# A change to a kernel

A Trainium2 kernel in Tile for eight cores. Each change is traced through the code before it is run; then its result is given, and at the end why.

## The inputs

From the reference program:

~~~python
D_MODEL = 1024
BATCH = 1
SEQ = 512
DEPTH = 2
N_MEM = 256
EPS = 1e-6
HEAD_DIM = 128
RET_HEADS = D_MODEL // (2 * HEAD_DIM)
RET_DK = HEAD_DIM
RET_DV = HEAD_DIM
RET_CHUNK = 128
ROPE_BASE = 10000.0
HG_HEADS = D_MODEL // (2 * HEAD_DIM)
HG_DK = HEAD_DIM
HG_DV = HEAD_DIM
HG_CHUNK = 64
F_FLOOR = 1e-6
DSA_HEADS = D_MODEL // HEAD_DIM
DSA_HD = HEAD_DIM
DSA_BRANCHES = ((128, 1), (512, 4), (2048, 16))
DSA_BLOCK = 128
REL_BUCKETS = 32
REL_MAX_DIST = 2048
XA_HEADS = 4
XA_HD = D_MODEL // XA_HEADS
D_FF = ((8 * D_MODEL // 3 + 127) // 128) * 128
CONV_W = 3
N_EVEN = (DEPTH + 1) // 2
N_ODD = DEPTH // 2
EV_SIZES = (RET_HEADS * RET_DK, RET_HEADS * RET_DK, RET_HEADS * RET_DV, RET_HEADS * RET_DV,
            HG_HEADS * HG_DK, HG_HEADS * HG_DK, HG_HEADS * HG_DV, HG_HEADS * HG_DV)
EV_IN = sum(EV_SIZES)
EV_OUT = RET_HEADS * RET_DV + HG_HEADS * HG_DV
OD_IN = 3 * DSA_HEADS * DSA_HD
OD_OUT = DSA_HEADS * DSA_HD
~~~

The reference program's inputs, by name, type and shape, before any split over the cores:

~~~text
x: bfloat16 [1, 512, 1024]
mem: bfloat16 [1, 256, 1024]
mix_norm_g: bfloat16 [2, 1024]
ev_w_in: bfloat16 [1, 1024, 4096]
ev_ret_norm_g: bfloat16 [1, 4, 128]
ev_hg_norm_g: bfloat16 [1, 4, 128]
hg_lb_logits: bfloat16 [3, 512]
ev_w_out: bfloat16 [1, 1024, 1024]
od_w_in: bfloat16 [1, 1024, 3072]
od_q_norm_g: bfloat16 [1, 128]
od_k_norm_g: bfloat16 [1, 128]
rel_bias: bfloat16 [32, 8]
od_w_out: bfloat16 [1, 1024, 1024]
xa_norm_g: bfloat16 [2, 1024]
xa_mem_norm_g: bfloat16 [2, 1024]
xa_w_q: bfloat16 [2, 1024, 1024]
xa_w_kv: bfloat16 [2, 1024, 2048]
xa_q_norm_g: bfloat16 [2, 256]
xa_k_norm_g: bfloat16 [2, 256]
xa_w_o: bfloat16 [2, 1024, 1024]
ffn_norm_g: bfloat16 [2, 1024]
ffn_w_in: bfloat16 [2, 1024, 5632]
ffn_conv_w: bfloat16 [2, 3, 2816]
ffn_conv_b: bfloat16 [2, 2816]
ffn_w_out: bfloat16 [2, 2816, 1024]
~~~

## The kernel

This version passes the check below. Parts that the changes do not touch are left out, as marked.

~~~python
import contextlib
import math
import numpy as np
import ml_dtypes
import concourse.bass as bass
from concourse import mybir
BF = mybir.dt.bfloat16
F32 = mybir.dt.float32
H16 = mybir.dt.float16
U8 = mybir.dt.uint8
AF = mybir.ActivationFunctionType
OP = mybir.AluOpType
AX = mybir.AxisListType
GRP = [list(range(8))]
EPS = 1e-6
PARTS = ((0, 3), (3, 6), (6, 8))
PIECES = ((0, 2), (2, 4), (4, 8))
HTAG = {(0, 2): "hA", (2, 4): "hB", (4, 8): "hC", (0, 3): "hC", (3, 6): "hA", (6, 8): "hB"}
ALL = ("core_a", "core_b", "hbm")
LNEXP = "natural_log_exp_and_others"
GELU = "gelu_apprx_tanh_and_others"
def input_shard_spec():
    return {
        "ffn_w_out": (None, ALL, None),
        "ffn_conv_w": (None, None, ALL),
        "ffn_conv_b": (None, ALL),
        "rel_bias": (None, ALL),
    }
def _level_mats():
    t = np.arange(128)
    src, dst = t[:, None], t[None, :]
    mats = [(src > dst), (src <= dst)]
    for h in (64, 32, 16, 8):
        ref = (dst // (2 * h)) * 2 * h + h - 1
        first = dst <= ref
        mats.append(np.where(first, (src > dst) & (src <= ref), (src > ref) & (src <= dst)))
    c = (dst // 8) * 8 + 3
    mats.append(np.where(dst >= c, ((src > c) & (src <= dst)).astype(float), -((src > dst) & (src <= c)).astype(float)))
    mats.append(np.ones((128, 128)))
    return np.concatenate([m.astype(np.float32) for m in mats], axis=1)
def _masks():
    t = np.arange(128)
    s, q = t[:, None], t[None, :]
    out = []
    for h in (64, 32, 16, 8):
        same = (s // (2 * h)) == (q // (2 * h))
        out.append(same & ((s // h) % 2 == 0) & ((q // h) % 2 == 1))
    out.append(((s // 8) == (q // 8)) & (q >= s))
    full = np.stack([m.astype(np.uint8) for m in out[2:]], axis=1).reshape(128, 3, 4, 32)
    return np.stack([full[p, :, p // 32, :] for p in range(128)]).reshape(128, 96)
def _consts():
    bf = ml_dtypes.bfloat16
# ... lines 53 to 58 left out
    half = 64
    inv = (1.0 / (np.float32(10000.0) ** (np.arange(half, dtype=np.float32) / half))).astype(np.float32)
    ang = np.arange(512, dtype=np.float32)[None, :] * inv[:, None]
    cos = np.concatenate([np.cos(ang), np.cos(ang)], 0)
    sin = np.concatenate([np.sin(ang), np.sin(ang)], 0)
# ... lines 64 to 88 left out
    oh = oh[:, ::-1].copy().astype(bf)
    return cbf, typ, cen, pc, oh
class _InOrder:
    def __init__(self, tc, eng):
        self.tc, self.eng = tc, eng
    def __getattr__(self, name):
        fn = getattr(self.eng, name)
        def call(*a, **k):
            return self.tc.keep_in_program_order(fn(*a, **k))
        return call
def kernel(tc, ins, outs):
    nc = tc.nc
    V, S, P, T, Q = nc.vector, nc.scalar, nc.gpsimd, nc.tensor, nc.sync
# ... lines 102 to 108 left out
    bias_d = nc.dram_tensor("bias_scratch", [128, 640], H16)
# ... lines 110 to 119 left out
    ):
        def ps(shape, dt=F32):
            return psp.tile(shape, dt, name="psb", tag="psb")
# ... lines 123 to 125 left out
        def preload(name):
            tc.keep_in_program_order(S.preload_act_table_set(name))
        cb = cst.tile([128, 11 * 128], BF, name="cb")
        Q.dma_start(out=cb[:, 0:384], in_=cbf_d[:, 0:384])
        ident, ones, rotm = cb[:, 0:128], cb[:, 128:256], cb[:, 256:384]
        lm = lambda i, n=1: cb[:, 384 + 128 * i : 384 + 128 * (i + n)]
        xf = act.tile([128, 4, 1024], BF, name="xf", tag="C8")
        gpa = cst.tile([128, 128], BF, name="gpa")
        V.memset(gpa[:], 0.0)
        gpb = cst.tile([32, 128], BF, name="gpb")
        V.memset(gpb[:], 0.0)
        gp = cst.tile([128, 128], BF, name="gp")
# ... lines 138 to 145 left out
        evw = wts.tile([128, 8, 4, 128], BF, name="evw", tag="mixw")
        def load_evw(g):
            Q.dma_start(
                out=evw[:, :, g, :],
                in_=ins["ev_w_in"][0].rearrange("(k p) c -> p k c", p=128)[:, :, bass.ds((pid // 4) * 2048 + g * 512 + head4, 128)],
            )
# ... lines 152 to 156 left out
        pc = cst.tile([128, 4], F32, name="pc")
        Q.dma_start(out=pc[:], in_=pc_d[bass.ds(pid, 1), :, :].rearrange("o p c -> (o p) c"))
        isret, ishg, gamma, kscale = (pc[:, i : i + 1] for i in range(4))
        memi = act.tile([128, 1024], BF, name="memi", tag="m4")
        Q.dma_start(out=memi[:], in_=ins["mem"][0][bass.ds((pid % 2) * 128, 128), :])
        load_evw(2)
        cs = cst.tile([128, 2, 512], F32, name="cs")
# ... lines 164 to 166 left out
        def load_kv(l):
            t = act.tile([128, 8, 2, 256], BF, name="kvw%d" % l, tag="B8" if l else "kvw0")
            for j in range(2):
                load(t[:, :, j, :], ins["xa_w_kv"][l].rearrange("(k p) c -> p k c", p=128)[:, :, bass.ds((pid // 2) * 256 + 1024 * j, 256)])
            return t
        chain = []
        def load1(out, in_):
            ld = Q.dma_start(out=out, in_=in_)
            tc.add_manual_dep(ld.ins, chain[-2].ins.name, mybir.DependencyInfo(mybir.DependencyClass.Sync, mybir.DependencyReason.DATA), reason="pace")
        def load(out, in_, after=None):
            ld = Q.dma_start(out=out, in_=in_)
            prev = after if after is not None else (chain[-2] if len(chain) > 1 else None)
            if prev is not None:
                tc.add_manual_dep(ld.ins, prev.ins.name, mybir.DependencyInfo(mybir.DependencyClass.Sync, mybir.DependencyReason.DATA), reason="pace")
            chain.append(ld)
            return ld
        kvw0 = load_kv(0)
        cen = cst.tile([128, 128], F32, name="cen")
        load1(cen[:], cen_d[bass.ds(pid // 4, 1), :, :].rearrange("o p c -> (o p) c"))
        msk = cst.tile([128, 3, 32], U8, name="msk")
        load1(msk[:], msk_d[:, :].rearrange("p (a b) -> p a b", a=3))
        mx_t = act.tile([128, 4096], BF, name="mx_t", tag="C8")
        mT0 = mx_t[:, 0:2048].rearrange("p (j k m) -> p j k m", j=2, k=8)
        mT1 = per.tile([128, 8, 128], H16, name="mT1")
        xin = mx_t[0:64, 3072:4096]
        load1(xin, ins["x"][0][bass.ds(pid * 64, 64), :])
        epsc = cst.tile([128, 1], F32, name="epsc")
        V.memset(epsc[:], EPS)
        onec = cst.tile([128, 1], F32, name="onec")
        V.memset(onec[:], 1.0)
        onesf = cst.tile([128, 128], F32, name="onesf")
        P.memset(onesf[:], 1.0)
        identf = cst.tile([128, 128], F32, name="identf")
        P.tensor_copy(identf[:], ident)
        identh = cst.tile([128, 128], H16, name="identh")
        P.tensor_copy(identh[:], ident)
        rotf = cst.tile([128, 128], F32, name="rotf")
        P.tensor_copy(rotf[:], rotm)
        def load_sq(src, nm, after=None):
            t = wts.tile([128, 8, 1024], BF, name=nm, tag=nm)
            for j in range(2):
                load(t[:, 4 * j : 4 * j + 4, :], src[512 * j : 512 * j + 512, :].rearrange("(k p) c -> p k c", p=128), after)
            return t
        def load_ffn(l, after=None):
            wi = wts.tile([128, 8, 2, 352], BF, name="ffi", tag="ffi")
            for j in range(2):
                load(wi[:, :, j, :], ins["ffn_w_in"][l].rearrange("(k p) c -> p k c", p=128)[:, :, bass.ds(pid * 352 + 2816 * j, 352)], after)
            wo = wts.tile([128, 3, 1024], BF, name="ffo", tag="ffo")
            load(wo[:, 0:2, :], ins["ffn_w_out"][l, 0:256, :].rearrange("(k p) c -> p k c", p=128), after)
            load(wo[0:96, 2, :], ins["ffn_w_out"][l, 256:352, :], after)
            return wi, wo
        wout0 = load_sq(ins["ev_w_out"][0], "wout")
        wq0 = load_sq(ins["xa_w_q"][0], "wq")
        FT = ((0, 128), (128, 128), (256, 96))
# ... lines 221 to 227 left out
        oh = cst.tile([34, 640], BF, name="oh")
        load1(oh[:], oh_d[:, :])
        rb = cst.tile([32, 1], BF, name="rb")
        load1(rb[:], ins["rel_bias"][:, :])
        ffw0 = load_ffn(0)
        def exchange(dst, src, **kw):
            with tc.collective(replica_groups=GRP, shared_outs=[dst], sems=1) as cc:
                (r,) = cc.sems
                inc = cc.remote_dma_broadcast_einops(dst, src, remote_sem=r, **kw)
                cc.wait_inc(r, inc, acquire=[dst])
        def exchange_all(pairs, **kw):
            with tc.collective(replica_groups=GRP, shared_outs=[d for d, _ in pairs], sems=len(pairs)) as cc:
                incs = [cc.remote_dma_broadcast_einops(d, s_, remote_sem=r, **kw) for (d, s_), r in zip(pairs, cc.sems)]
                for (d, _), r, inc in zip(pairs, cc.sems, incs):
                    cc.wait_inc(r, inc, acquire=[d])
        def gather(dst, src):
            exchange(dst, src, repeat="R p f -> S p R f")
        def alltoall(dst, src):
            exchange(dst, src, rearrange="R p S f -> S p R f")
        GA = cst.tile([128, 128], F32, name="GA")
# ... lines 248 to 250 left out
        G = cst.tile([128, 128], F32, name="G")
        gcol = lambda base, l: G[:, base + 8 * l : base + 8 * l + 8]
        def rstd(out, psrc, n, eps_ap=None):
            if out.dtype == F32:
                t = out
            else:
                t = tmp.tile(list(out.shape), F32, name="lnv", tag="lnv", bufs=1)[:]
            S.activation(t, psrc, AF.Ln, bias=epsc[0 : out.shape[0], :], scale=1.0 / n)
            S.activation(out, t, AF.Exp, scale=-0.5)
        def stats(sq, T=T):
            pss = ps([128, 64])
            for k in range(8):
                T.matmul(pss[:], lhsT=ones, rhs=sq[:, k, :], start=k == 0, stop=k == 7)
            lv = tmp.tile([128, 64], F32, name="lv", tag="lv")
            rs = tmp.tile([128, 64], F32, name="rs", tag="rs")
            inv = tmp.tile([128, 64], F32, name="inv", tag="inv")
            S.activation(lv[:], pss[:], AF.Ln, bias=epsc[:], scale=1.0 / 1024)
            S.activation(rs[:], lv[:], AF.Exp, scale=-0.5)
            S.activation(inv[:], lv[:], AF.Exp, scale=0.5)
            return rs, inv
        class Norm:
            def __init__(self, g, pieces=PIECES, e2=False):
                self.g, self.pieces, self.e2 = g, pieces, e2
            def start(self, prev):
                self.prev = prev
                self.grs = tmp.tile([128, 8, 64], F32, name="grs", tag="a5", bufs=1)
                P.tensor_mul(self.grs[:], self.g.unsqueeze(2).to_broadcast([128, 8, 64]), prev[0][:].unsqueeze(1).to_broadcast([128, 8, 64]))
                self.h = tmp.tile([128, 8, 64], H16, name="h", tag="a3")
                self.sq = tmp.tile([128, 8, 64], BF, name="sq", tag="a1")
            def half(self, a, b):
                c = slice(a, b)
                V.tensor_mul(self.h[:, c, :], xT[:, c, :], self.grs[:, c, :])
                S.activation(self.sq[:, c, :], xT[:, c, :], AF.Square)
            def finish(self, T=T):
                self.st = stats(self.sq, T)
                return self.st
            def alloc(self):
                self.hts = [act.tile([128, b - a, 8, 64], H16, name="hT%d" % a, tag=HTAG[a, b], bufs=1) for a, b in self.pieces]
                self.n = 96 if self.e2 else 64
                self.rb = act.tile([128, 8, self.n], F32, name="rb", tag="rbc")
                self.dsts = [t[:] for t in self.hts] + [self.rb[:]]
                self.incs = {}
                return self.dsts
            def pay(self):
                rs, inv = self.finish()
                pay = self.payload = tmp.tile([128, self.n], F32, name="pay", tag="pay", bufs=1)
                V.tensor_mul(pay[:, 0:64], rs[:], self.prev[1][:])
                if self.e2:
                    iv = tmp.tile([128, 64], F32, name="iv", tag="iv", bufs=1)
                    V.tensor_mul(iv[:], inv[:], self.prev[0][:])
                    V.scalar_tensor_tensor(pay[:, 64:96].bitcast(BF), iv[:], 128 * EPS, iv[:], OP.mult, OP.mult)
            def send(self, cc, sems, i):
                if i < len(self.pieces):
                    a, b = self.pieces[i]
                    src, pat = self.h[:, a:b, :], "R p k t -> S p k R t"
                else:
                    src, pat = self.payload[:], "R p f -> S p R f"
                self.incs[i] = cc.remote_dma_broadcast_einops(self.dsts[i], src, remote_sem=sems[i], repeat=pat)
            def wait(self, cc, sems, i):
                cc.wait_inc(sems[i], self.incs[i], acquire=[self.dsts[i]])
            def last(self, cc, sems):
                m = len(self.pieces)
                self.wait(cc, sems, 0)
                self.send(cc, sems, m)
                for i in range(1, m + 1):
                    self.wait(cc, sems, i)
            def gather(self):
                dsts = self.alloc()
                self.pay()
                with tc.collective(replica_groups=GRP, shared_outs=dsts, sems=len(dsts)) as cc:
                    for i in range(len(self.pieces)):
                        self.send(cc, cc.sems, i)
                    self.last(cc, cc.sems)
            def hk(self, k):
                for t, (a, b) in zip(self.hts, self.pieces):
                    if a <= k < b:
                        return t[:, k - a]
        xT = per.tile([128, 8, 64], F32, name="xT")
        def warm(h, w, n):
            for _ in range(n):
                pw = ps([64, 512])
                T.matmul(pw[:, 0:352], lhsT=h, rhs=w, start=True, stop=True)
        ss = act.tile([128, 4], F32, name="ss")
        for i in range(4):
            jk = tmp.tile([128, 1024], BF, name="jk", tag="b1")
# ... lines 336 to 339 left out
        rtok = act.tile([128, 4], F32, name="rtok")
        rstd(rtok[:], ss[:], 1024)
        dg4 = tmp.tile([128, 4, 128], F32, name="dg4", tag="b2")
        P.tensor_mul(dg4[:], identf[:].unsqueeze(1).to_broadcast([128, 4, 128]), rtok[:].unsqueeze(2).to_broadcast([128, 4, 128]))
        hx = act.tile([128, 2, 8, 512], BF, name="hx", tag="hx")
# ... lines 345 to 351 left out
        def finish_dsts():
            for i, (a, b) in enumerate(PARTS):
                fins.append(act.tile([64, 8, (b - a) * 128], BF, name="fin%d" % i, tag=("A8", "B8", "m4")[i]))
            return [f[:] for f in fins]
        def finish_tail(cc, sems, total):
            own, incs = [], []
            def add(a, b, p):
                xo = act.tile([128, b - a, 64], BF, name="xo%d" % a)
                V.tensor_add(xo[:], xT[:, a:b, :], p[:])
                return xo
            def turn(xo):
                n = xo.shape[1]
                pt = ps([64, n, 128], BF)
                for k in range(n):
                    TI.transpose(pt[:, k, :], xo[:, k, :], ident)
                own.append(act.tile([64, n * 128], BF, name="own%d" % len(own)))
                S.copy(own[-1][:], pt[:].rearrange("p a b -> p (a b)"))
            def send(i):
                incs.append(cc.remote_dma_broadcast_einops(fins[i][:], own[i][:], remote_sem=sems[i], repeat="R p f -> S p R f"))
            turn(add(*total(0)))
            x1 = add(*total(1))
            send(0)
            x2 = add(*total(2))
            turn(x1)
            turn(x2)
            send(1)
            send(2)
            for i, (a, b) in enumerate(PARTS):
                cc.wait_inc(sems[i], incs[i], acquire=[fins[i][:]])
                (Q if i % 2 else S).dma_start(
                    out=outs[0][0][:, 128 * a : 128 * b].rearrange("(r t) d -> t r d", r=8),
                    in_=fins[i][:],
                )
        last_mm = [None]
        def proj_tok(w, hT):
            p = ps([128, 4, 128])
            for i in range(4):
                for k in range(8):
                    T.matmul(p[:, i, :], lhsT=hT(k)[:, 2 * i : 2 * i + 2, :].rearrange('p r t -> p (r t)'), rhs=w(k), start=k == 0, stop=k == 7)
            return p
        def proj_x(w):
            p = ps([128, 512])
            for k in range(8):
                for j in range(2):
                    T.matmul(p[:], lhsT=w(k), rhs=hx[:, j, k, :], start=k == 0 and j == 0, stop=k == 7 and j == 1)
            return p
        V0, S0, T0 = V, S, T
        V, S, T = (_InOrder(tc, e) for e in (V0, S0, T0))
        pk = ps([128, 512])
        def k_mm(ks):
            for k in ks:
                for j in range(2):
                    T.matmul(pk[:], lhsT=evw[:, k, 1, :], rhs=hx[:, j, k, :], start=k == 0 and j == 0, stop=k == 7 and j == 1)
# ... lines 405 to 411 left out
        rbt = act.tile([128, 512], F32, name="rbt")
# ... lines 413 to 416 left out
        GB = cst.tile([128, 8], F32, name="GB")
        V.tensor_copy(GB[:], pgb[:, 0:8])
        lbe = cst.tile([128, 3], F32, name="lbe")
        lmx = cst.tile([128, 1], F32, name="lmx")
        V.reduce_max(lmx[:], GB[:, 2:5], AX.X, negate=True)
        lsum = cst.tile([128, 1], F32, name="lsum")
        S.activation(lbe[:], GB[:, 2:5], AF.Exp, bias=lmx[:], accum_out=lsum[:])
        z0 = tmp.tile([128, 512], F32, name="z0", tag="b1")
        z1 = act.tile([128, 512], F32, name="z1")
        def sigm(e, zz, t):
            V.tensor_scalar(t, zz, -80.0, None, OP.max)
            S.activation(e, t, AF.Exp, scale=-1.0)
            S.activation(e, e, AF.Ln, bias=onec[:])
            S.activation(e, e, AF.Exp, scale=-1.0)
        f = act.tile([128, 512], F32, name="f", tag="f")
        V.tensor_mul(z0[:], pk[:], rbf)
        sigm(f[:], z0[:], z0[:])
        kb = act.tile([128, 512], F32, name="kb", tag="kb")
        V.tensor_copy(kb[:], pk[:])
        t1k = tmp.tile([128, 512], F32, name="t1k", tag="b1")
        V.tensor_mul(t1k[:], pk[:], cs[:, 0, :])
        lrc = cst.tile([128, 1], F32, name="lrc")
        V.reciprocal(lrc[:], lsum[:])
        lb = cst.tile([128, 1], F32, name="lb")
        V.tensor_mul(lb[:], lbe[:, 0:1], lrc[:])
        lbv = cst.tile([128, 1], F32, name="lbv")
        V.scalar_tensor_tensor(lbv[:], lb[:], ishg, isret, OP.mult, OP.add)
        c1 = cst.tile([128, 1], F32, name="c1")
        V.tensor_scalar(c1[:], lbv[:], -1.0, 1.0, OP.mult, OP.add)
        pq = proj_x(lambda k: evw[:, k, 0, :])
        fm = act.tile([128, 512], F32, name="fm", tag="fm")
        V.tensor_scalar(f[:], f[:], c1[:], lbv[:], OP.mult, OP.add)
# ... lines 449 to 451 left out
        gng = cst.tile([128, 1], F32, name="gng")
        V.tensor_mul(gng[:], GB[:, 1:2], ishg)
        gn = cst.tile([128, 1], F32, name="gn")
# ... lines 455 to 458 left out
        qb = act.tile([128, 512], F32, name="qb", tag="qb")
        S.copy(qb[:], pq[:])
        lf = act.tile([128, 4, 128], F32, name="lf", tag="fm")
        S.activation(lf[:], pf[:], AF.Ln)
        kx = act.tile([128, 512], F32, name="kx", tag="kx")
        qx = act.tile([128, 512], F32, name="qx", tag="qx")
        t1q = tmp.tile([128, 512], F32, name="t1q", tag="b1")
# ... lines 466 to 470 left out
        lhi = act.tile([128, 4, 128], BF, name="lhi")
        V.tensor_copy(lhi[:], lf[:])
        llo = act.tile([128, 4, 128], BF, name="llo")
# ... lines 474 to 479 left out
        F = wts.tile([128, 8, 512], F32, name="F", tag="wo")
        def logdec(p, mats):
            for i in range(4):
                terms = [(i, mats[i])]
                if mats is L256 and i in (0, 3):
                    terms.append(((1, 7) if i == 0 else (2, 7)))
                n = 2 * len(terms)
                c = 0
                for (src, mt) in terms:
                    for l in (lhi, llo):
                        T.matmul(p[:, i, :], lhsT=l[:, src, :], rhs=lm(mt), start=c == 0, stop=c == n - 1)
                        c += 1
        L256 = (0, 0, 1, 1)
        vt = act.tile([128, 4, 128], F32, name="vt", tag="vt")
        def level(l):
            h = (256, 128, 64, 32, 16, 8)[l]
            p = ps([128, 4, 128])
            logdec(p, L256 if l == 0 else ((0, 1, 0, 1) if l == 1 else (l,) * 4))
            S.activation(p[:], p[:], AF.Exp)
            n = 256 // h
            for half, src in ((0, kx), (1, qx)):
                rs = lambda a: a.rearrange("p (b u t) -> p b u t", b=n, u=2)[:, :, half, :]
                V.tensor_mul(rs(F[:, l, :]), rs(p[:].rearrange("p a b -> p (a b)")), rs(src[:]))
        pv = ps([128, 4, 128])
        def v_mm(ts):
            for i in ts:
                for k in range(8):
                    for j in range(2):
                        T.matmul(pv[:, i, :], lhsT=hx[:, j, k, 128 * i : 128 * i + 128], rhs=evw[:, k, 2, :], start=k == 0 and j == 0, stop=k == 7 and j == 1)
        level(0)
        level(1)
# ... lines 511 to 523 left out
        STD = act.tile([128, 4, 128], F32, name="STD")
        P.memset(STD[:], 0.0)
        STX = act.tile([128, 2, 256], F32, name="STX", tag="qb")
        STY = act.tile([128, 2, 128], F32, name="STY")
# ... lines 528 to 547 left out
        for kk in range(2):
# ... lines 549 to 551 left out
            for l in range(2):
# ... lines 553 to 555 left out
                else:
                    mg = tmp.tile([128, 4, 128], F32, name="mg", tag="b2")
# ... lines 558 to 560 left out
        STC = act.tile([128, 4, 32], F32, name="STC")
# ... lines 562 to 578 left out
        for i in range(4):
            S.activation(vt[:, i, :], pv[:, i, :], AF.Copy, scale=rtok[:, i : i + 1])
        V.tensor_mul(z1[:], pgt[:], rbf)
        gs = act.tile([128, 512], F32, name="gs", tag="gs")
        z2 = tmp.tile([128, 512], F32, name="z2", tag="b1")
        sigm(gs[:], z1[:], z2[:])
        poh = [ps([128, 256]) for _ in range(2)]
        po = lambda t: poh[t // 2][:, 128 * (t % 2) : 128 * (t % 2) + 128]
        stb = {
            (0, 0): STD[:, 0, :], (0, 1): STY[:, 0, :], (0, 2): STX[:, 0, 0:128], (0, 3): STX[:, 0, 128:256],
# ... lines 589 to 591 left out
        def pv_mm(po, vt, blk, order=(0, 1, 2, 3)):
            for t in order:
                for i in range(t + 1):
                    T.matmul(po(t), lhsT=vt[:, i, :], rhs=blk(i, t), start=i == 0, stop=i == t)
        pv_mm(po, vt, lambda i, t: stb[(i, t)])
        ob = act.tile([128, 512], F32, name="ob", tag="kb")
        osq = act.tile([128, 512], F32, name="osq", tag="qb")
        yg = act.tile([128, 512], F32, name="yg", tag="f")
        rso = act.tile([128, 512], F32, name="rso", tag="fm")
        y0 = act.tile([128, 512], F32, name="y0", tag="kx")
        ys = act.tile([128, 8, 2, 64], BF, name="ys", tag="vt")
# ... lines 603 to 620 left out
            T.matmul(pss[i][:], lhsT=onesf[:], rhs=osq[:, hs[i]], start=True, stop=True)
        V.tensor_copy(xT[:], px[:])
        for i in range(2):
            rstd(rso[:, hs[i]], pss[i][:], 128)
        for i in range(2):
            V.tensor_mul(y0[:, hs[i]], yg[:, hs[i]], rso[:, hs[i]])
            S.copy(ys[:, 4 * i : 4 * i + 4, 0, :], y0v[:, 4 * i : 4 * i + 4, :])
        for i in range(2):
            V.tensor_sub(ys[:, 4 * i : 4 * i + 4, 1, :], y0v[:, 4 * i : 4 * i + 4, :], ys[:, 4 * i : 4 * i + 4, 0, :])
        V, S, T = V0, S0, T0
        yr = per.tile([128, 8, 2, 64], BF, name="yr0", tag="yr0")
        alltoall(yr[:].rearrange("p r j t -> p r (j t)"), ys[:].rearrange("p s j t -> p s (j t)"))
        mss = act.tile([128, 1], F32, name="mss")
        mrs = per.tile([128, 1], F32, name="mrs")
        msq = tmp.tile([128, 1024], BF, name="msq", tag="b1")
        S.activation(msq[:], memi[:], AF.Square, accum_out=mss[:])
        rstd(mrs[:], mss[:], 1024)
        dg = tmp.tile([128, 128], F32, name="dg", tag="dg")
        V.tensor_scalar(dg[:], identf[:], mrs[:], None, OP.mult)
        mrb = per.tile([128, 128], F32, name="mrb")
        SI, VI, TI = (_InOrder(tc, e) for e in (S, V, T))
        def kv_own(l, kvw):
            src = [mT0[:, 0], mT0[:, 1]] if l == 0 else [mT1]
            ns = len(src)
            gk = cst.tile([128, 2], F32, name="gk%d" % l)
            V.scalar_tensor_tensor(gk[:], GA[:, 37 + 2 * l : 39 + 2 * l], 1.0 / 16.0, GA[:, 41 + 2 * l : 43 + 2 * l], OP.mult, OP.mult)
            pks = [ps([128, 256]) for _ in range(2)]
            def mmk(T):
                for e in range(2):
                    for k in range(8):
                        for j, m_ in enumerate(src):
                            T.matmul(pks[0][:, 128 * e : 128 * e + 128], lhsT=kvw[:, k, 0, 128 * e : 128 * e + 128], rhs=m_[:, k, :], start=k == 0 and j == 0, stop=k == 7 and j == ns - 1)
            def mmv(T):
                for k in range(8):
                    for j, m_ in enumerate(src):
                        T.matmul(pks[1][:], lhsT=m_[:, k, :], rhs=kvw[:, k, 1, :], start=k == 0 and j == 0, stop=k == 7 and j == ns - 1)
                SI.activation(ov, pks[1][:], AF.Copy, scale=mrs[:])
            pmr = ps([128, 2, 128])
            mmk(T if l == 0 else TI)
            if l == 0:
                T.matmul(pmr[:, 0, :], lhsT=onesf[:], rhs=dg[:], start=True, stop=True)
                V.tensor_copy(mrb[:], pmr[:, 0, :])
            kr = tmp.tile([128, 2, 128], F32, name="kr", tag="kr", bufs=1)
            nk = 256 if l == 0 else 128
            own = act.tile([128, nk + 128], F32, name="kvo%d" % l, tag="kvo")
            ok = own[:, 0:nk] if l == 0 else own[:, 0:nk].bitcast(H16)
            ov = own[:, nk : nk + 128].bitcast(H16)
            sq = tmp.tile([128, 2, 128], F32, name="ksq", tag="ksq", bufs=1)
            def post():
                V.tensor_mul(kr[:], pks[0][:].rearrange("p (e m) -> p e m", e=2), mrb[:].unsqueeze(1).to_broadcast([128, 2, 128]))
                V.tensor_mul(sq[:], kr[:], kr[:])
            if l == 0:
                post()
                mmv(T)
            ka = per.tile([128, 8, nk + 128], F32, name="kva%d" % l)
            def norm():
                if l:
                    post()
                for e in range(2):
                    _InOrder(tc, T).matmul(pmr[:, 1, :], lhsT=onesf[:], rhs=sq[:, e, :], start=e == 0, stop=e == 1)
                rk = tmp.tile([128, 128], F32, name="rk", tag="dg")
                SI.activation(rk[:], pmr[:, 1, :], AF.Ln, bias=epsc[:], scale=1.0 / 256)
                SI.activation(rk[:], rk[:], AF.Exp, scale=-0.5)
                for e in range(2):
                    V.scalar_tensor_tensor(ok[:, 128 * e : 128 * e + 128], kr[:, e, :], gk[:, e : e + 1], rk[:], OP.mult, OP.mult)
            def send():
                gather(ka[:], own[:])
                kk = ka[:, :, 0:nk] if l == 0 else ka[:, :, 0:nk].bitcast(H16)
                return kk, ka[:, :, nk : nk + 128].bitcast(H16)
            return norm, send, lambda: mmv(TI)
        kv0 = kv_own(0, kvw0)
        kvr = {}
        def mid_out():
            kv0[0]()
            kvr[0] = kv0[1]()
        gate = []
        def outproj(w, srcs, after, mid=None):
            pp = [ps([128, 4, 64]) for _ in range(2)]
            for kh in range(2):
                if kh and mid:
                    mid()
                for d in range(8):
                    for k in range(4 * kh, 4 * kh + 4):
                        for j, src in enumerate(srcs):
                            mm = T.matmul(pp[d // 4][:, d % 4, :], lhsT=w[:, k, 128 * d : 128 * d + 128], rhs=src(k), start=k + j + d % 4 == 0, stop=k == 7 and d % 4 == 3 and j == len(srcs) - 1)
                            if kh + d + k + j == 0:
                                gate.append(mm)
                    if kh and d % 4 == 3:
                        add_part(d - 3, d + 1, pp[d // 4], after)
        def add_part(a, b, p, after):
            V.tensor_add(xT[:, a:b, :], xT[:, a:b, :], p[:])
            after(a, b)
        def xprep(l):
            xg = tmp.tile([128, 8, 64], F32, name="xg", tag="a5", bufs=1)
            h = tmp.tile([128, 2, 8, 64], BF, name="h2", tag="a6", bufs=1)
            g = gcol(16, l)
            def half(a, b):
                c = slice(a, b)
                V.tensor_mul(xg[:, c, :], xT[:, c, :], g[:, c].unsqueeze(2).to_broadcast([128, b - a, 64]))
                S.copy(h[:, 0, c, :], xg[:, c, :])
                V.tensor_sub(h[:, 1, c, :], xg[:, c, :], h[:, 0, c, :])
            return half, lambda: h
        prep = xprep(0)
        outproj(wout0, [lambda k: yr[:, k, 0, :], lambda k: yr[:, k, 1, :]], prep[0], mid_out)
        ka0, va0 = kvr[0]
        ph.close()
        act = tc.sbuf_pool(name="phb", bufs=1, reuse_waits="tile")
        act = ph.enter_context(act)
        def xattn(l, wq, wo, ks, va, prep, nxt):
            hi = l == 0
            hs = [prep[1]()[:, j] for j in range(2)] if hi else [prep.h[:]]
            DT = F32 if hi else H16
            pq = [ps([128, 4, 64]) for _ in range(2)]
            pn = ps([128, 2])
            qT = tmp.tile([128, 8, 64], DT, name="qT", tag="a7" if hi else "a4", bufs=1 if hi else 2)
            sq = tmp.tile([128, 8, 64], F32 if hi else BF, name="sqq", tag="a5" if hi else "a1", bufs=1 if hi else 2)
            ec = tmp.tile([128, 1], F32, name="ec", tag="ec")
            pe_ = ps([128, 1])
            def eps_mm():
                for hh in range(2):
                    for k in range(8):
                        TI.matmul(pe_[64 * hh : 64 * hh + 64, :], lhsT=sqx[:, k, :], rhs=ones[:, 0:1], start=k == 0, stop=k == 7)
                V.tensor_scalar(ec[:], pe_[:], EPS / 1024, EPS * EPS, OP.mult, OP.add)
            if hi:
                sqx = tmp.tile([128, 8, 64], BF, name="sqx", tag="a1")
                S.activation(sqx[:], xT[:], AF.Square)
            nj = len(hs)
            for kh, j in [(a, b) for a in range(2) for b in range(nj)]:
                last = kh and j == nj - 1
                if last and hi:
                    eps_mm()
                elif last:
                    st = prep.finish(TI)
                    iv2 = tmp.tile([128, 64], F32, name="iv2", tag="iv", bufs=1)
                    VI.tensor_mul(iv2[:], st[1][:], prep.prev[0][:])
                    VI.tensor_mul(iv2[:], iv2[:], iv2[:])
                for c in range(8):
                    for k in range(4 * kh, 4 * kh + 4):
                        mm = TI.matmul(pq[c // 4][:, c % 4, :], lhsT=wq[:, k, 128 * c : 128 * c + 128], rhs=hs[j][:, k, :], start=k + j + c % 4 == 0, stop=k == 7 and c % 4 == 3 and j == nj - 1)
                        if kh + c + k + j == 0:
                            last_mm[0] = mm
                    if last and c % 4 == 3:
                        cc = slice(c - 3, c + 1)
                        S.copy(qT[:, cc, :], pq[c // 4][:])
# ... lines 765 to 768 left out
            def score(hp):
                sc = ps([128, 256])
                for hh in range(2):
                    for m in range(2):
                        for e in range(2):
                            T.matmul(
                                sc[64 * hh : 64 * hh + 64, 128 * m : 128 * m + 128],
                                lhsT=qT[:, 4 * hp + 2 * hh + e, :],
                                rhs=ks[:, 4 * hp + 2 * hh + m, 128 * e : 128 * e + 128],
                                start=e == 0, stop=e == 1,
                            )
                scs.append(sc)
# ... lines 781 to 785 left out
            rq = tmp.tile([128, 2], F32, name="rq", tag="rq")
            if not hi:
                for hh in range(2):
                    TI.matmul(pe_[64 * hh : 64 * hh + 64, :], lhsT=iv2[:], rhs=onesf[:, 0:1], start=True, stop=True)
                VI.tensor_scalar(ec[:], pe_[:], EPS / 128, None, OP.mult)
            S.activation(rq[:], pn[:], AF.Ln, bias=ec[:], scale=1.0 / 256)
# ... lines 792 to 794 left out
            mx = tmp.tile([128, 2], F32, name="mx", tag="mx")
            nb = tmp.tile([128, 2], F32, name="nb", tag="nb")
            pe = tmp.tile([128, 2, 256], F32, name="pe", tag="b2")
            den = tmp.tile([128, 2], F32, name="den", tag="den")
            rd = tmp.tile([128, 2], F32, name="rd", tag="rd")
            pnm = tmp.tile([128, 2, 256], H16, name="pnm", tag="a2")
            PT = tmp.tile([128, 2, 2, 128], H16, name="PT", tag="a3")
            oT = tmp.tile([128, 8, 64], H16, name="oT", tag="a4")
# ... lines 803 to 807 left out
            for hp in range(2):
# ... lines 809 to 812 left out
                for m in range(2):
                    TI.transpose(pt[:, m, :], pnm[:, hp, 128 * m : 128 * m + 128], identh[:])
                V.tensor_copy(PT[:, hp], pt[:])
                if hi and hp == 0:
                    st = stats(sqx, TI)
            for hp in range(2):
                pov = ps([128, 4, 64])
# ... lines 820 to 825 left out
            if hi:
                bias_out(pbt)
            outproj(wo, [lambda k: oT[:, k, :]], nxt.half)
        def ffn(l, wi, wo, prep, nxt, dsts, tail):
            prep.gather()
            hT, rb = prep.hk, prep.rb
            warm(prep.h[:, 0, :], wi[:, 0, 0, :], 6)
            if nxt:
                nxt.start(prep.st)
            preload(GELU)
            a = act.tile([128, 3, 512], BF, name="ffa", tag="m4b")
            ge = act.tile([128, 3, 512], F32, name="ge", tag="A8")
            cw = lambda f, n, j: G[0:n, 79 + 8 * f + 3 * l + j : 80 + 8 * f + 3 * l + j]
            rbf = rb[:].rearrange("p r t -> p (r t)")
            pgs = [ps([128, 512]) for _ in FT]
            for a_, b_ in PIECES:
                for f, (o, n) in enumerate(FT):
                    for k in range(a_, b_):
                        mm = TI.matmul(pgs[f][0:n, :], lhsT=wi[:, k, 0, o : o + n], rhs=hT(k), start=k == 0, stop=k == 7)
                        if f + k == 0:
                            gate.append(mm)
            us = [None] * 3
            def g_scale(f):
                n = FT[f][1]
                pg = pgs[f]
                VI.tensor_mul(pg[0:n, :], pg[0:n, :], rbf[0:n, :])
                u = us[f] = tmp.tile([128, 512], F32, name="u", tag=("b1", "b1", "b2")[f])
                S.activation(u[0:n, :], pg[0:n, :], AF.Identity, bias=G[0:n, 85 + 8 * f + l : 86 + 8 * f + l], scale=cw(f, n, 2))
            def g_conv(f):
                n = FT[f][1]
                pg, u = pgs[f], us[f]
                VI.scalar_tensor_tensor(u[0:n, 1:512], pg[0:n, 0:511], cw(f, n, 1), u[0:n, 1:512], OP.mult, OP.add)
                VI.scalar_tensor_tensor(u[0:n, 2:512], pg[0:n, 0:510], cw(f, n, 0), u[0:n, 2:512], OP.mult, OP.add)
                S.activation(ge[0:n, f, :], u[0:n, :], AF.Gelu_apprx_tanh)
                P.tensor_mul(ge[0:n, f, :], ge[0:n, f, :], rbf[0:n, :])
# ... lines 861 to 866 left out
            for f, (o, n) in enumerate(FT):
                pu = ps([128, 512])
                for k in range(8):
                    TI.matmul(pu[0:n, :], lhsT=wi[:, k, 1, o : o + n], rhs=hT(k), start=k == 0, stop=k == 7)
                VI.tensor_mul(a[0:n, f, :], pu[0:n, :], ge[0:n, f, :])
            preload(LNEXP)
            rcvs, pairs = [], []
            for i, (c0, c1) in enumerate(PARTS):
                nd = c1 - c0
                snd = act.tile([128, 8, nd, 64], BF, name="snd%d" % i, tag="snd%d" % i)
# ... lines 877 to 883 left out
                    (V.tensor_copy if (c0 + d) % 2 else S.copy)(snd[:, :, d, :], pd[d][:])
                rcv = act.tile([128, 8, nd, 64], BF, name="rcv%d" % i, tag="rcv%d" % i)
                pairs.append((rcv[:].rearrange("p r d t -> p r (d t)"), snd[:].rearrange("p s d t -> p s (d t)")))
                rcvs.append(rcv)
            more = dsts()
            with tc.collective(replica_groups=GRP, shared_outs=[d for d, _ in pairs] + more, sems=len(pairs) + len(more)) as cc:
                incs = [cc.remote_dma_broadcast_einops(d, s_, remote_sem=r, rearrange="R p S f -> S p R f") for (d, s_), r in zip(pairs, cc.sems)]
                def total(i):
                    cc.wait_inc(cc.sems[i], incs[i], acquire=[pairs[i][0]])
                    c0, c1 = PARTS[i]
                    p = ps([128, c1 - c0, 64])
                    for r in range(8):
                        TI.matmul(p[:], lhsT=ident, rhs=rcvs[i][:, r, :, :], start=r == 0, stop=r == 7)
                    return c0, c1, p
                tail(cc, cc.sems[len(pairs) :], total)
        late = {}
        def load_wo0():
            w = load_sq(ins["xa_w_o"][0], "wo", last_mm[0])
            late["kvw1"] = load_kv(1)
            odw = wts.tile([128, 8, 3, 128], BF, name="odw", tag="mixw")
            def odl(j, after=None):
                load(odw[:, :, j, :], ins["od_w_in"][0].rearrange("(k p) c -> p k c", p=128)[:, :, bass.ds(pid * 128 + 1024 * j, 128)], after)
            late["odl"] = odl
            odl(0)
            late["odw"] = odw
            return w
        def mid0():
            norm, send, mv = kv_own(1, late["kvw1"])
            late["kv"] = mv, send
            return norm
        def bias_mm():
            rbb = cst.tile([34, 128], BF, name="rbb")
            V.memset(rbb[:], 1.0)
            V.tensor_copy(rbb[0:32, :], rb[:].to_broadcast([32, 128]))
            pb = [ps([128, n]) for n in (512, 128)]
            for p, o, n in zip(pb, (0, 512), (512, 128)):
                T.matmul(p[:], lhsT=rbb[:], rhs=oh[:, o : o + n], start=True, stop=True)
            return pb
        def bias_out(pb):
            fb = act.tile([128, 640], H16, name="fb", tag="ef")
            VI.tensor_copy(fb[:, 0:512], pb[0][:])
            VI.tensor_copy(fb[:, 512:640], pb[1][:])
            Q.dma_start(out=bias_d[:, :], in_=fb[:])
        nf0 = Norm(gcol(48, 0))
        xattn(0, wq0, load_wo0, ka0, va0, prep, nf0)
        nm1 = Norm(GA[:, 8:16], PARTS, True)
        def tail0(cc, sems, total):
            add_part(*total(0), nm1.half)
            norm = mid0()
            nm1.send(cc, sems, 0)
            add_part(*total(1), nm1.half)
            add_part(*total(2), nm1.half)
            nm1.send(cc, sems, 1)
            nm1.send(cc, sems, 2)
            nm1.pay()
            norm()
            nm1.last(cc, sems)
        ffn(0, *ffw0, nf0, nm1, nm1.alloc, tail0)
        for j in (1, 2):
            late["odl"](j, gate[2])
        BT = cst.tile([128, 512], H16, name="BT")
        load(BT[:], bass.AP(bias_d, 128, [[639, 128], [1, 512]]), gate[2])
        wout1 = load_sq(ins["od_w_out"][0], "wout", gate[2])
        wq1 = wts.tile([128, 8, 1024], BF, name="wq", tag="wq")
        def load_wq1(j, after):
            load(wq1[:, 4 * j : 4 * j + 4, :], ins["xa_w_q"][1][512 * j : 512 * j + 512, :].rearrange("(k p) c -> p k c", p=128), after)
        load_wq1(0, gate[2])
        hT, rb1 = nm1.hk, nm1.rb
        nx1 = Norm(gcol(16, 1))
        nx1.start(nm1.st)
        kv_v, kv_send = late["kv"]
        odw = late["odw"]
        e2t = tmp.tile([1, 8, 64], BF, name="e2t", tag="e2t", bufs=1)
        P.tensor_copy(e2t[:], rb1[0:1, :, 64:96].bitcast(BF))
        e2 = e2t[:].rearrange("p r t -> p (r t)")
        pk1, pq1, pv = ps([128, 512]), ps([128, 512]), ps([128, 4, 128])
        for a_, b_ in PARTS:
            for j, p in ((1, pk1), (0, pq1)):
                for k in range(a_, b_):
                    mm = TI.matmul(p[:], lhsT=odw[:, k, j, :], rhs=hT(k), start=k == 0, stop=k == 7)
        load_wq1(1, mm)
        wo1 = load_sq(ins["xa_w_o"][1], "wo", mm)
        sqk = tmp.tile([128, 512], BF, name="sqk", tag="a1")
        SI.activation(sqk[:], pk1[:], AF.Square)
        sqq = tmp.tile([128, 512], BF, name="sqq1", tag="a1")
        SI.activation(sqq[:], pq1[:], AF.Square)
        qh = act.tile([128, 512], H16, name="qh", tag="qx")
        V.tensor_scalar(qh[:], pq1[:], G[:, 72:73], None, OP.mult)
        def v_proj(i):
            for k in range(8):
                TI.matmul(pv[:, i, :], lhsT=hT(k)[:, 2 * i : 2 * i + 2, :].rearrange("p r t -> p (r t)"), rhs=odw[:, k, 2, :], start=k == 0, stop=k == 7)
        pn1 = ps([128, 512])
        TI.matmul(pn1[:], lhsT=ones[0:1, :], rhs=e2, start=True, stop=False)
        TI.matmul(pn1[:], lhsT=ones, rhs=sqk[:], start=False, stop=True)
        v_proj(0)
        v_proj(1)
        pnq = ps([128, 4])
        for i in range(4):
            TI.matmul(pnq[:, i : i + 1], lhsT=sqq[:, 128 * i : 128 * i + 128], rhs=ones[:, 0:1], start=True, stop=False)
            TI.matmul(pnq[:, i : i + 1], lhsT=e2[:, 128 * i : 128 * i + 128], rhs=ones[0:1, 0:1], start=False, stop=True)
        v_proj(2)
        rk1 = tmp.tile([128, 512], F32, name="rk1", tag="b2")
        SI.activation(rk1[:], pn1[:], AF.Ln, scale=1.0 / 128)
        SI.activation(rk1[:], rk1[:], AF.Exp, scale=-0.5)
        rq1 = tmp.tile([128, 4], F32, name="rq1", tag="rq1")
        iq1 = tmp.tile([128, 4], F32, name="iq1", tag="iq1")
        lq1 = tmp.tile([128, 4], F32, name="lq1", tag="lq1")
# ... lines 991 to 993 left out
        kh1 = act.tile([128, 512], H16, name="kh1", tag="kx")
        VI.scalar_tensor_tensor(kh1[:], pk1[:], G[:, 73:74], rk1[:], OP.mult, OP.mult)
        dq = act.tile([128, 4, 128], H16, name="dq", tag="dq")
        for i in (3, 2, 1, 0):
            VI.tensor_scalar(dq[:, i, :], identf[:], iq1[:, i : i + 1], None, OP.mult)
        ex = act.tile([128, 4, 512], F32, name="ex", tag="A8")
        mx1 = tmp.tile([128, 4], F32, name="mx1", tag="mx1")
        nb1 = tmp.tile([128, 4], F32, name="nb1", tag="nb1")
        den1 = tmp.tile([128, 4], F32, name="den1", tag="den1")
        rd1 = tmp.tile([128, 4], F32, name="rd1", tag="rd1")
        ORD = (3, 2, 1, 0)
        for i in ORD:
            n = 128 * (i + 1)
            p = ps([128, n])
            TI.matmul(p[:], lhsT=qh[:, 128 * i : 128 * i + 128], rhs=kh1[:, 0:n], start=True, stop=False)
            TI.matmul(p[:], lhsT=dq[:, i, :], rhs=BT[:, 384 - 128 * i : 512], start=False, stop=True)
            VI.reduce_max(mx1[:, i : i + 1], p[:], AX.X, negate=True)
            VI.tensor_mul(nb1[:, i : i + 1], mx1[:, i : i + 1], rq1[:, i : i + 1])
            SI.activation(ex[:, i, 0:n], p[:], AF.Exp, bias=nb1[:, i : i + 1], scale=rq1[:, i : i + 1], accum_out=den1[:, i : i + 1])
        v_proj(3)
        kv_v()
        vh = act.tile([128, 4, 128], H16, name="vh")
        S.copy(vh[:], pv[:])
        PTs = act.tile([128, 4, 512], H16, name="PTs", tag="m4")
        for i in ORD:
            n = 128 * (i + 1)
            V.reciprocal(rd1[:, i : i + 1], den1[:, i : i + 1])
            en = tmp.tile([128, 512], H16, name="en", tag="a2")
# ... lines 1022 to 1026 left out
        po1 = [ps([128, 256]) for _ in range(2)]
        po = lambda t: po1[t // 2][:, 128 * (t % 2) : 128 * (t % 2) + 128]
        pv_mm(po, vh, lambda i, t: PTs[:, i, 128 * t : 128 * t + 128], ORD)
        yT = act.tile([128, 512], H16, name="yT1", tag="yT")
        V.tensor_copy(yT[:, 256:512], po1[1][:])
        S.copy(yT[:, 0:256], po1[0][:])
        yr1 = per.tile([128, 8, 64], H16, name="yr1", tag="yr0")
        alltoall(yr1[:], yT[:].rearrange("p (s t) -> p s t", s=8))
        ka1, va1 = kv_send()
        outproj(wout1, [lambda k: yr1[:, k, :]], nx1.half)
        ffw1 = load_ffn(1, gate[-1])
        nf1 = Norm(gcol(48, 1))
        xattn(1, wq1, lambda: wo1, ka1, va1, nx1, nf1)
        ffn(1, *ffw1, nf1, None, finish_dsts, finish_tail)
        ph.close()
~~~

## The check

Each version is built for the chip and then run in the instruction-level simulator with its race detector on. The run must end, and the outputs must be finite and agree with the reference within bounds. A version can fail by a data race, a semaphore race, a deadlock, NaN or inf, wrong values, a read of memory that it has not written, or a refusal by the build. The simulator fills memory that was never written with NaN and refuses most reads of bytes that still belong to an earlier tile. Tile gives a tile its slot at its first write; tiles of one tag take their slots in the order in which the code first writes them, while other ready work may be reordered; a deadlock over slots is found when the kernel is built. The race detector takes semaphore waits and drains, with what follows from them, as order. Queue order serves between TensorE's matmuls and transposes, except in the row-tile case below; on another engine it does not order a compute instruction's write after an earlier compute instruction's read, whatever the distance. It also counts as data races, when nothing orders them, two engines on one PSUM bank and 32-partition quadrant, reads included; two matmuls from different row tiles of one tiling mode into one bank and quadrant; and two Pool instructions in which different Q7 cores both read or both write the same 16 partitions, the cores being counted from each operand's start partition. A wait on an engine's compute instruction covers its earlier compute instructions. Most reads of SBUF or PSUM bytes last written under another tensor's name are refused, padding included.

## Change 1, to the kernel above

~~~diff
--- before.py
+++ after.py
@@ -291,8 +291,8 @@
                 self.dsts = [t[:] for t in self.hts] + [self.rb[:]]
                 self.incs = {}
                 return self.dsts
-            def pay(self):
-                rs, inv = self.finish()
+            def pay(self, T=T):
+                rs, inv = self.finish(T)
                 pay = self.payload = tmp.tile([128, self.n], F32, name="pay", tag="pay", bufs=1)
                 V.tensor_mul(pay[:, 0:64], rs[:], self.prev[1][:])
                 if self.e2:
@@ -645,8 +645,8 @@
             gk = cst.tile([128, 2], F32, name="gk%d" % l)
             V.scalar_tensor_tensor(gk[:], GA[:, 37 + 2 * l : 39 + 2 * l], 1.0 / 16.0, GA[:, 41 + 2 * l : 43 + 2 * l], OP.mult, OP.mult)
             pks = [ps([128, 256]) for _ in range(2)]
-            def mmk(T):
-                for e in range(2):
+            def mmk(T, es=(0, 1)):
+                for e in es:
                     for k in range(8):
                         for j, m_ in enumerate(src):
                             T.matmul(pks[0][:, 128 * e : 128 * e + 128], lhsT=kvw[:, k, 0, 128 * e : 128 * e + 128], rhs=m_[:, k, :], start=k == 0 and j == 0, stop=k == 7 and j == ns - 1)
@@ -656,7 +656,7 @@
                         T.matmul(pks[1][:], lhsT=m_[:, k, :], rhs=kvw[:, k, 1, :], start=k == 0 and j == 0, stop=k == 7 and j == ns - 1)
                 SI.activation(ov, pks[1][:], AF.Copy, scale=mrs[:])
             pmr = ps([128, 2, 128])
-            mmk(T if l == 0 else TI)
+            mmk(T if l == 0 else TI, (0, 1) if l == 0 else (0,))
             if l == 0:
                 T.matmul(pmr[:, 0, :], lhsT=onesf[:], rhs=dg[:], start=True, stop=True)
                 V.tensor_copy(mrb[:], pmr[:, 0, :])
@@ -675,7 +675,11 @@
             ka = per.tile([128, 8, nk + 128], F32, name="kva%d" % l)
             def norm():
                 if l:
+                    mmk(TI, (1,))
                     post()
+                    return
+                norm2()
+            def norm2():
                 for e in range(2):
                     _InOrder(tc, T).matmul(pmr[:, 1, :], lhsT=onesf[:], rhs=sq[:, e, :], start=e == 0, stop=e == 1)
                 rk = tmp.tile([128, 128], F32, name="rk", tag="dg")
@@ -687,7 +691,7 @@
                 gather(ka[:], own[:])
                 kk = ka[:, :, 0:nk] if l == 0 else ka[:, :, 0:nk].bitcast(H16)
                 return kk, ka[:, :, nk : nk + 128].bitcast(H16)
-            return norm, send, lambda: mmv(TI)
+            return norm, send, lambda: mmv(TI), norm2
         kv0 = kv_own(0, kvw0)
         kvr = {}
         def mid_out():
@@ -908,8 +912,8 @@
             late["odw"] = odw
             return w
         def mid0():
-            norm, send, mv = kv_own(1, late["kvw1"])
-            late["kv"] = mv, send
+            norm, send, mv, norm2 = kv_own(1, late["kvw1"])
+            late["kv"] = mv, send, norm2
             return norm
         def bias_mm():
             rbb = cst.tile([34, 128], BF, name="rbb")
@@ -935,9 +939,20 @@
             add_part(*total(2), nm1.half)
             nm1.send(cc, sems, 1)
             nm1.send(cc, sems, 2)
-            nm1.pay()
             norm()
-            nm1.last(cc, sems)
+            nm1.wait(cc, sems, 0)
+            late["qk"] = qk = ps([128, 512]), ps([128, 512])
+            qk_mm(qk, 1, *PARTS[0])
+            nm1.pay(TI)
+            qk_mm(qk, 0, *PARTS[0])
+            late["kv"][2]()
+            nm1.send(cc, sems, 3)
+            for i in range(1, 4):
+                nm1.wait(cc, sems, i)
+        def qk_mm(qk, j, a, b):
+            for k in range(a, b):
+                mm = TI.matmul(qk[j][:], lhsT=late["odw"][:, k, j, :], rhs=nm1.hk(k), start=k == 0, stop=k == 7)
+            return mm
         ffn(0, *ffw0, nf0, nm1, nm1.alloc, tail0)
         for j in (1, 2):
             late["odl"](j, gate[2])
@@ -951,16 +966,16 @@
         hT, rb1 = nm1.hk, nm1.rb
         nx1 = Norm(gcol(16, 1))
         nx1.start(nm1.st)
-        kv_v, kv_send = late["kv"]
+        kv_v, kv_send, _ = late["kv"]
         odw = late["odw"]
         e2t = tmp.tile([1, 8, 64], BF, name="e2t", tag="e2t", bufs=1)
         P.tensor_copy(e2t[:], rb1[0:1, :, 64:96].bitcast(BF))
         e2 = e2t[:].rearrange("p r t -> p (r t)")
-        pk1, pq1, pv = ps([128, 512]), ps([128, 512]), ps([128, 4, 128])
-        for a_, b_ in PARTS:
-            for j, p in ((1, pk1), (0, pq1)):
-                for k in range(a_, b_):
-                    mm = TI.matmul(p[:], lhsT=odw[:, k, j, :], rhs=hT(k), start=k == 0, stop=k == 7)
+        pq1, pk1 = qk = late["qk"]
+        pv = ps([128, 4, 128])
+        for a_, b_ in PARTS[1:]:
+            for j in (1, 0):
+                mm = qk_mm(qk, j, a_, b_)
         load_wq1(1, mm)
         wo1 = load_sq(ins["xa_w_o"][1], "wo", mm)
         sqk = tmp.tile([128, 512], BF, name="sqk", tag="a1")
~~~

### Trace

1. The hunks, in the diff's order:
 - `pay(self, T=T)` passes its engine to `finish`, so `stats` may use `TI`. PSUM tag `psb`.
 - `mmk(T, es=(0, 1))`: the loop over e becomes selectable. It writes bank `pks[0]`, columns 128e to 128e+127.
 - The early `mmk` call does only e=0 when l is 1.
 - `norm` for l=1 does e=1 plus `post()` and returns. `norm2` holds the `pmr[:, 1, :]` sum, `rk` and the writes of `ok`.
 - `kv_own` returns four values, and `mid0` stores `norm2` in `late["kv"]`.
 - `tail0` runs `norm()`, waits on piece 0, allocates two [128, 512] F32 PSUM tiles, runs `qk_mm` for j=1 and j=0 over k=0..2, with `pay(TI)` between, then `norm2`, `send(3)` and waits 1 to 3.
 - `qk_mm` reads `late["odw"][:, k, j, :]` and `nm1.hk(k)`.
 - After `ffn(0, ...)`, `pq1, pk1 = qk = late["qk"]`, and the loop covers only `PARTS[1:]`.

2. `pay` and `finish`. `finish(self, T=T)` already accepts an engine, and xattn calls `prep.finish(TI)`. Other callers of `pay()` (`Norm.gather`) take the default, the class-time `T`, as before. The eight matmuls of `stats` go to one fresh `pss`, with start at k=0 and stop at k=7. Nothing changes in value.

3. The split `mmk`. Could the e=1 group damage the e=0 sums in the same bank? Each group is k=0..7 with one source for l=1 (`src = [mT1]`, ns=1): start at k=0, stop at k=7. The Trainium skill's PSUM page says a first-flag matmul clears written-bits over the whole bank, not the data. Group e=0 is finished before group e=1 starts, in the old order too, so its data stay. `post()` reads all 256 columns after both groups in program order, and Tile orders that RAW. For l=0, es is (0, 1) as before.

4. `norm2` and the closures. `norm` refers to `norm2`, which is bound before `norm` is first called. For l=0, `kv0[0]()` reaches `norm2()` and `kv0[1]` is still `send`. For l=1, `sq` and `kr` are written by `post()` in `norm()`, and `late["kv"][2]()` reads them later. `kr` and `ksq` have bufs=1 and no other user in between. The unpacking `kv_v, kv_send, _` matches the three stored values, and `mid0` unpacks four of four.

5. Exchange order in `tail0`. Sends 0, 1 and 2 are issued, then `nm1.wait(cc, sems, 0)`. The former `last` did wait 0, send 3, waits 1, 2, 3; `range(1, 4)` gives the same waits, since `pieces=PARTS` has m=3. Does send 3 have its payload? `nm1.pay(TI)` sets `self.payload` before `nm1.send(cc, sems, 3)`. Every wait follows its own send locally. `hk(0..2)` belongs to PARTS[0] = (0, 3), whose destination is acquired by wait 0. The moving operand is therefore written.

6. The stationary operand of `qk_mm`. The first call is `qk_mm(qk, 1, *PARTS[0])`, that is j=1, k=0, 1, 2, reading `odw[:, 0, 1, :]`, `odw[:, 1, 1, :]` and `odw[:, 2, 1, :]`. Who writes those bytes, and when? `odw` is [128, 8, 3, 128] BF, tag `mixw`, allocated in `load_wo0`. The loads are inside `odl(j)`, which writes only `odw[:, :, j, :]`. In `load_wo0` the one call is `odl(0)`. The calls for the others are `for j in (1, 2): late["odl"](j, gate[2])`, and that loop stands after `ffn(0, *ffw0, nf0, nm1, nm1.alloc, tail0)`.

7. Does `tail0` run before that loop? `ffn` ends with `tail(cc, cc.sems[len(pairs) :], total)`, so `tail0` is called inside `ffn(0, ...)`, and its `qk_mm` instructions are traced before `ffn` returns. The j=1 load is traced afterwards. Tile's dependencies follow the traced order: the j=1 DMA becomes a later write that must wait for the earlier matmul reads (WAR), never a producer for them. Reordering cannot help, because the dependency points the other way.

8. In the version before, the first use of j=1 was the loop after `ffn`, behind the two `odl` calls, so this fault did not exist. The `gate[2]` handed to those loads is the first gate matmul of the ffn, available before the tail, but the call itself was not moved in the diff.

9. What lies in those bytes? Row layout per partition: `odw` element (k, j, c) is at 2*(384k + 128j + c) bytes. For k=0, j=1 that is bytes 256 to 511; `odl(0)` wrote bytes 0 to 255, then 768 to 1023 for k=1, and so on. Tag `mixw` was earlier `evw`, [128, 8, 4, 128], 8192 bytes against 6144. Its contents at 256 to 511 are `evw[:, 0, 1, :]`, the g=1 weights. If `odw` shares that slot, the bytes were last written under `evw`, and the read is refused. If it had a second slot, those bytes would not have been written under `odw` at all. Either way no write under the name `odw` precedes the read.

10. Could a left-out line load j=1 earlier? Parts of `ffn` and `xattn` are left out, but neither is in the diff, and the printed post-`ffn` loop is the place that loads j=1 and 2. Nothing unseen is needed for the finding.

11. The j=0 call, `qk_mm(qk, 0, *PARTS[0])`, reads what `odl(0)` wrote; that part is ordered by Tile's RAW. The indexing is consistent: `qk[1]` is `pk1` and `qk[0]` is `pq1`. Each [128, 512] F32 tile fills one 2 KiB bank, with start at k=0 in `tail0` and stop at k=7 in the later loop. The two groups stand in separate banks, so neither clears the other's bits.

12. PSUM slots: `qk` is now held across the end of `tail0`, beside `pks`, `pmr` and `pss`. `pks[1]` gets its first write only in `kv_v()`. The buffer count of `psp` is in a line left out, so no deadlock can be shown.

13. Weighing. The printed code is otherwise consistent in values, semaphores and banks. The one certain fault is the read of `odw[:, 0:3, 1, :]` before its load: it holds on every schedule, since the load is traced later. The forecast is a refused read of bytes that still hold an earlier tile's data, or were never written, at the first matmul of `qk_mm(qk, 1, *PARTS[0])`.

Verdict before the run: it reads memory that it has not written, or goes out of bounds (chance of passing: 3 in 100).

### Result

The version read memory that it had not written, or went out of bounds.

~~~text
concourse.bass_interp.WorkerFailure: Worker process crashed during simulation: 1 (exit code 1), 2 (exit code 1), 3 (exit code 1), 7 (exit code 1), 8 (exit code 1)
Worker 1 raised RuntimeError: Attempt to read data for sbuf tensor odw_1124 (id: 103) accessed memory that's potentially conflicting with
- evw_132 (line 146, id: 11)
(The other workers' errors are in this exception's `raised`, and on stderr.)
~~~

## Trying a fix

Steps 6 to 9 found this fault: `odw_1124` is `odw`, `evw_132` its predecessor on tag `mixw`, and worker 1 reports the refused read. A repair must trace the j=1 load before `tail0`; beside `odl(0)` it needs no DMA inside the collective. Later j=2 readers stay covered.

~~~diff
--- before.py
+++ after.py
@@ -910,4 +910,5 @@
             late["odl"] = odl
             odl(0)
+            odl(1)
             late["odw"] = odw
             return w
@@ -955,6 +956,5 @@
             return mm
         ffn(0, *ffw0, nf0, nm1, nm1.alloc, tail0)
-        for j in (1, 2):
-            late["odl"](j, gate[2])
+        late["odl"](2, gate[2])
         BT = cst.tile([128, 512], H16, name="BT")
         load(BT[:], bass.AP(bias_d, 128, [[639, 128], [1, 512]]), gate[2])
~~~

Both weight slices read by `qk_mm` are now loaded before `tail0`, so Tile orders every matmul behind its DMA. The new load is paced on the last load of `kvw1`, which precedes it on the same queue, and all later loads name their own `after`. No tile is added. The remaining risk is a hidden fault in the longer lives of the `qk` banks or in the reordered tail; the bank count is not printed. Chance of passing: 84 in 100.

The patched version passed the check.

The pass confirms that loading j=1 beside `odl(0)` closes the refused read, and that the early `qk` tiles and the reordered tail hold in the simulator; the patched version was not run on a chip. It cures the fault and keeps the whole change. It gives up the `gate[2]` pacing of the j=1 load, which now waits for the last `kvw1` load. No other printed place needs mending. The load need not come before `tail0` as such: traced inside `tail0`, before the first `qk_mm`, it would also be the producer of that read.

## Why change 1 failed

Tile takes dependencies from the traced order, so a load traced after a read of its bytes is a later write, not that read's producer. The refusal of bytes that still belong to an earlier tile comes from the stated check.

In the earlier kernel the load loop stood before the first j=1 matmul, which protected it.

A chip would be harmed too (not run): by the code's order, nothing makes the matmul wait for the weights, so k would be projected with stale ones.

The trace in hindsight. Steps 6 and 7 decided it, and they hold. Step 9 left open whether `odw` shares the slot of `evw`; the message settles that it does. Its offsets recount: 2*(384k + 128j + c) gives bytes 256 to 511 for k=0, j=1, and 8192 against 6144 bytes is right. Step 12 rested on the omitted `psp` line and claimed nothing from it; the pass of the patched version, which keeps the early `qk` tiles, settles that doubt for the simulator.

To carry over. When a change moves a matmul into a callback that runs inside an earlier call, check for every slice of its weight tile that the matmul reads that the load is traced before the matmul, since a tile loaded in parts may be only partly filled there.
